# A change to a kernel

A Trainium2 kernel in raw Bass. Each change is traced through the code before it is run; then its result is given, and at the end why.

## The inputs

From the reference program:

~~~python
D_MODEL = 1024
BATCH = 1
SEQ = 512
DEPTH = 1
GRID_W = 64
CTX_LEN = 256
HEAD_DIM = 64
N_Q_HEADS = 8
N_KV_HEADS = 2
Q_PER_KV = N_Q_HEADS // N_KV_HEADS
ATTN_WIDTH = N_Q_HEADS * HEAD_DIM
KV_WIDTH = N_KV_HEADS * HEAD_DIM
WINDOW = 128
BLOCK = 128
ROPE_BASE = 10000.0
ROPE_PAIRS = HEAD_DIM // 4
CONV_WIDTH = D_MODEL // 2
CONV_K = 3
PEER_HEADS = 8
PEER_KEY_DIM = 256
PEER_N_KEYS = 128
PEER_N_EXPERTS = PEER_N_KEYS * PEER_N_KEYS
PEER_TOPK = 16
PEER_CHUNK = 128
N_MOD = 6
EPS = 1e-6
NEG_INF = -1e30
PROJ_SIZES = (ATTN_WIDTH, KV_WIDTH, KV_WIDTH, CONV_WIDTH, CONV_WIDTH, CONV_WIDTH, D_MODEL, D_MODEL)
PROJ_WIDTH = sum(PROJ_SIZES)
PROJ_SPLITS = tuple(int(s) for s in np.cumsum(PROJ_SIZES)[:-1])
KV_START = ATTN_WIDTH
KV_END = ATTN_WIDTH + 2 * KV_WIDTH
DEPTH_2 = 2
CHUNK = 64
N_MIXERS = 2
MLSTM_HEADS = 4
MLSTM_DK = 128
MLSTM_DV = 256
CONV_W = 4
POOL_WINDOWS = (2, 4, 8, 16)
POOL_GROUPS = 4
POOL_GW = D_MODEL // POOL_GROUPS
MEM_LEN = 256
XATTN_HEADS = 4
def setup_inputs(seed=0):
    out = dict(first_inputs(seed))
    for name, value in second_inputs(seed + 1).items():
        if name != "x":
            out[name + "_2"] = value
    return out
def setup_inputs(seed=0):
    import zlib
    import numpy as np
    out = dict(_drawn_inputs(seed))
    spreads = {}
    factors = {'attn_sink': 8.0,
     'final_g': 2.722,
     'mlstm_norm_g_2': 137.648,
     'pool_scale_2': 62.54,
     'mlp_b1_2': 8.0,
     'mlp_b2_2': 6.344}
    for name, (base, spread) in spreads.items():
        noise = np.random.default_rng([zlib.crc32(name.encode()), seed]).standard_normal(out[name].shape)
        drawn = base * np.exp(spread * noise) if base else spread * noise
        out[name] = jnp.asarray(drawn.astype(out[name].dtype))
    for name, factor in factors.items():
        out[name] = (out[name] * factor).astype(out[name].dtype)
    return out
~~~

## The kernel

This version passes the check below. Parts that the changes do not touch are left out, as marked.

~~~python
from contextlib import ExitStack
import concourse.bass as bass
from concourse import mybir
import numpy as np
ALU = mybir.AluOpType
ACT = mybir.ActivationFunctionType
AX = mybir.AxisListType
F32 = mybir.dt.float32
F32R = mybir.dt.float32r
U32 = mybir.dt.uint32
P = 128
D = 1024
KB = D // P
T = 512
TT = T // P
# ... lines 16 to 26 left out
PICKS = 128
UNIT = 32
NPICKS = T // P * PICKS
UNITS = NPICKS // UNIT
EARLY = NPICKS // 2
MEM_AT, MEM_EVERY = 96, 8
H = T // 2
# ... lines 34 to 49 left out
for _name, _n in (("ident", P), ("ones", P), ("perm", P), ("iota", P), ("utri", P), ("band", 3 * P), ("cos", T),
                  ("sin", T), ("cnt", 4 * 16),
                  ("pair", 64)):
# ... lines 53 to 101 left out
    for half in range(2):
# ... lines 103 to 114 left out
SECTIONS, DONE, NTILES = plan()
DIRECT = range(SECTIONS["memk"][0], SECTIONS["lstm1"][0])
# ... lines 117 to 122 left out
def out_banks():
    first, last = SECTIONS["lstm0"][1], SECTIONS["lstm1"][1]
# ... lines 125 to 128 left out
BACK_RING = 4
# ... lines 130 to 139 left out
def back_places():
    lstm, core, lout, xq, xo, mlp, pool, xq3, xo3, mlp3 = (
        SECTIONS[name][0] for name in ("lstm1", "core1", "lout1", "xq2", "xo2", "mlp2", "pool1", "xq3", "xo3", "mlp3"))
# ... lines 143 to 175 left out
def last_tiles():
    at, last = -1, []
    for kind, count in DONE:
        at = count - 1 if kind == "tile" else at
# ... lines 180 to 185 stand in the diff
               "xo1": 1.2}
    names = list(weights) + ["lstm1"]
    length = {n: weights[a] for a, b in zip(names, names[1:]) for n in range(SECTIONS[a][0], SECTIONS[b][0])}
    gaps = {SECTIONS["lout0"][0] + 7: 3.5, SECTIONS["pool0"][0] + 1: 3.5, SECTIONS["mlp0"][0] + 63: 8,
# ... lines 190 to 228 left out
    before, uses, last = [], [], {}
# ... lines 230 to 236 left out
def on_dve(p):
    return 336 <= p < 462 and p // 2 % 2 == 1 and p % PICKS < PICKS - 4
ON_PE = [sum(not on_dve(q) for q in range(p)) for p in range(NPICKS + 1)]
ON_DVE = [p - ON_PE[p] for p in range(NPICKS + 1)]
TOP_AT = {u: 2 + 16 * (u - 1) for u in range(1, UNITS)}
TOP_UNIT = {at: u for u, at in TOP_AT.items()}
N3 = 6
SEMAPHORES = (
    "tile_done", "early_done", "bank_free0", "bank_free1", "bank_free2", "bank_free3", "w_loaded0", "w_loaded1",
    "w_loaded2", "w_loaded3", "w_split", "consts_in", "tables_in", "vecs_in", "ctx_in", "conds_in", "mod_dot", "mod_in0",
    "mod_in1", "mod_in2", "mod_in3", "x_in", "mod_used", "stored",
    "zeros_set", "w_upper", "values_turned", "values_copied", "summed", "stats_read",
# ... lines 249 to 255 stand in the diff
    "rows_ready", "decay_turned", "floor_read", "max_spread", "lstm_weighted",
    "qk_ready", "head_rms_read", "decay_copied", "decay_arg", "floor_spread",
    "head_squares", "head_rms", "lstm_split", "pool_split", "back_loaded0", "back_loaded1", "back_loaded2", "back_loaded3",
    "back_free0", "back_free1", "back_done", "back_start", "back_hidden", "x_scores_read", "x_scores", "x_probs", "x_turned_copied",
    "x_turned", "split9", "split10",
    "split11", "split13", "split14", "hidden_split", "squared", "inverse_ready",
    "root_ready", "mean_spread", "inverse_spread", "scaled", "affine_done", "mod_ready", "shift_ready", "attn_exp",
    "conv_in", "best_ready", "best_exp", "mem_in", "peer_added",
# ... lines 264 to 266 left out
def build(nc, a, out):
    ctx = ExitStack()
    with ctx:
# ... lines 270 to 272 left out
        def sem(name):
            return sems[name]
# ... lines 275 to 279 left out
        xres = sb("xres", [P, KB, T])
# ... lines 281 to 301 left out
        back_w = placed("back_w", [P, BACK_RING, 1024], split_at)
# ... lines 303 to 305 left out
        psum = ctx.enter_context(nc.psum_tensor("psum", [P, 8, 512], F32))
        def const(name, rows=P):
            at, n = _CONST[name]
            return consts[0:rows, at:at + n]
        def vec(name, j, rows=P):
            return vecs[0:rows, _VEC[name][0] + j:_VEC[name][0] + j + 1]
# ... lines 312 to 314 left out
        ident, ones = const("ident"), const("ones")
# ... lines 316 to 331 left out
        v_tok = tiles_of(6912, TT, P)
# ... lines 333 to 341 left out
        scores_all = tiles_of(0, TT, HP, KEYS)
# ... lines 343 to 345 left out
        tokens = work[:, :, :].rearrange("p k t -> p (k t)").rearrange("p (t d) -> p t d", t=TT)
        diags = [flat_acc[:, 512:768].rearrange("p (a n) -> p a n", a=2),
                 consts[:, _CONST["perm"][0]:_CONST["perm"][0] + 256].rearrange("p (a n) -> p a n", a=4)]
        def diag(p):
            return diags[0][:, p % 2, :] if p < EARLY else diags[1][:, ON_PE[p] % 4, :]
        spare = const("band")
        top_v, top_i, top_f = (spare[:, 64 * j:64 * j + 64] for j in range(3))
        inner, gelus, weights = (spare[:, 192 + 64 * j:256 + 64 * j] for j in range(3))
        bests = [const("perm")[:, 32 * j:32 * j + 32] for j in range(4)]
        rank = const("iota")[:, 0:TOPK]
        shifts, totals = small[:, 44:46], small[:, 46:48]
        indices = const("cos").bitcast(U32)
        gates = const("sin")
# ... lines 359 to 361 left out
        def peer_tokens(t, r, half):
            place = slots[SLOT[PICKS * t + PICKS - 1]][:, r * D:(r + 1) * D]
            return place[:, half * T:(half + 1) * T]
# ... lines 365 to 373 left out
        lv = tiles_of(4096, TT, D)
        row_sum = lk[:, :, H:T]
# ... lines 376 to 380 left out
        frow, mrow = const("cos", 4)[:, 0:H], const("sin", 4)[:, 0:H]
# ... lines 382 to 387 left out
        def unit(u):
            m, g, qt = u // 8, u // 4 % 2, u % 4
            return m, g, qt, max(0, qt - 1), min(TT - 1, qt + 1)
        def bank(b):
            return psum[:, b, :]
# ... lines 393 to 403 stand in the diff
            return SECTIONS[f"conv{i}"][1]
        def attn_product(u):
            if u < 10:
                return SECTIONS[f"conv{u + 2}"][1] + 1
            return SECTIONS["gates"][1] + GATE_OUTS.index(("value", u))
# ... lines 409 to 420 left out
        back_loaded = [sem(f"back_loaded{s}") for s in range(BACK_RING)]
        back_free = [sem(f"back_free{q}") for q in range(2)]
        back_done = sem("back_done")
        def wait_back_read(eng, p):
            eng.wait_ge(back_free[p % 2], BACK_READS[p])
# ... lines 426 to 435 left out
        def wait_bank(eng, o, shift=0):
            if OUT_TURN[o]:
                eng.wait_ge(bank_free[OUT_BANK[o]], OUT_TURN[o] + shift)
# ... lines 439 to 450 left out
        def mix_window(eng, step, k, half, pad, y, done):
            w = WINDOWS[k // 2]
            x, tail = xres[:, k, H * half:H * half + H], ptail[:, k, :]
            step(eng.tensor_tensor(pad[:, 0, 17:], x[:, 1:H], x[:, 0:H - 1], ALU.add))
            step(eng.tensor_tensor(pad[:, 0, 16:17], x[:, 0:1], tail[:, 15:16], ALU.add))
            step(eng.tensor_tensor(pad[:, 0, 1:16], tail[:, 1:16], tail[:, 0:15], ALU.add))
            step.settle()
            at, shift = 0, 2
            while shift < w:
                step(eng.tensor_tensor(pad[:, 1 - at, shift:], pad[:, at, shift:], pad[:, at, 0:16 + H - shift],
                                       ALU.add))
# ... lines 462 to 479 left out
        def _(sp):
            sp.dma_start(xres[:, :, :], a["xT"].rearrange("(k p) t -> p k t", p=P)).then_inc(sem("x_in"), 16)
# ... lines 482 to 521 left out
            def load_back(j):
                if j >= BACK_RING:
                    sp.wait_ge(back_done, j - BACK_RING + 1)
                sp.dma_start(back_w[:, j % BACK_RING, :], a["back"][j]).then_inc(back_loaded[j % BACK_RING], 16)
            for slot in (0, 1):
                last = max(p for p in range(NPICKS) if SLOT[p] == slot)
                assert not on_dve(last) and last < NPICKS - 1
                sp.wait_ge(sem("pick_used"), ON_PE[last] + 1)
# ... lines 530 to 539 left out
            for half in range(2):
                for k in range(KB):
                    sp.wait_ge(sem("affine_done"), 8 * (3 + 2 * N3 + half) + k + 1)
# ... lines 543 to 546 left out
        def _(pool):
# ... lines 548 to 550 left out
            def gather(p):
# ... lines 552 to 556 left out
                elif q is None and slot == 10:
                    pool.wait_ge(sem("tokens_copied"), 2 * TT)
# ... lines 559 to 568 left out
            def slot_left(q):
                if q % PICKS == PICKS - 1:
                    pool.wait_ge(sem("peer_turned"), 2 * (q // PICKS) + 2)
                elif on_dve(q):
                    pool.wait_ge(sem("pick_added"), ON_DVE[q] + 1)
                else:
                    pool.wait_ge(sem("pick_used"), ON_PE[q] + 1)
# ... lines 576 to 579 left out
            pool.wait_ge(sem("affine_done"), 8 * ni + 1)
            step(pool.memset(ppad_odd[:, :, 0:16], 0.0))
            step.settle()
            for k in POOL_ODD:
                pool.wait_ge(sem("affine_done"), 8 * ni + k + 1)
                mix_window(pool, step, k, 1, ppad_odd, y_h[:, k, :], sem("odd_pooled"))
        @block.tensor
        def _(pe):
# ... lines 588 to 685 left out
            def product_of_x(n, o):
                wait_tile(pe, n)
                wait_bank(pe, o)
                feature_product(out_bank(o), n % RING, XH, XL, range(KB), last_sem=early_done)
            def product_of_context(n, o, ready=None):
                wait_bank(pe, o)
                feature_product(out_bank(o)[:, 0:CT], n % RING, CH, CL, range(KB), ready=ready, last_sem=tile_done)
# ... lines 693 to 713 left out
            def attn_scores(u):
                m, g, qt, lo, hi = unit(u)
                rows = slice(64 * g, 64 * g + 64)
                if u:
                    pe.wait_ge(sem("scores_read"), u)
                qs = q_rope[rows, m, qt * P:(qt + 1) * P]
                for j, kt in enumerate(range(lo, hi + 1)):
                    pe.matmul(wide(4, 640)[:, j * P:(j + 1) * P], qs, k_rope[rows, kt * P:(kt + 1) * P],
                              start=True, stop=True)
                nl = hi - lo + 1
                for j in range(2):
                    c = (nl + j) * P
                    mm = pe.matmul(wide(4, 640)[:, c:c + P], qs, k_ctx[rows, j * P:(j + 1) * P], start=True, stop=True)
                mm.then_inc(sem("scores_ready"), 1)
            def attn_turn(u):
# ... lines 729 to 733 left out
                for j in range(nk):
                    mm = pe.transpose(wide(6, 640)[:, j * P:(j + 1) * P], probs[:, u % 2, j * P:(j + 1) * P], ident)
                mm.then_inc(sem("turned"), 1)
            def attn_values(u):
                m, g, qt, lo, hi = unit(u)
                rows = slice(64 * g, 64 * g + 64)
# ... lines 740 to 742 left out
                for j, kt in enumerate(list(range(lo, hi + 1)) + [0, 1]):
                    vs = (v_tok[:, kt, 64 * g:64 * g + 64] if j < hi - lo + 1 else v_ctx[:, kt, 64 * g:64 * g + 64])
                    mm = pe.matmul(out_bank(o)[rows, 0:P], vs, probsT[:, j * P:(j + 1) * P],
# ... lines 746 to 765 left out
            for i in range(GATES):
                wait_tile(pe, n + i)
                wait_bank(pe, gate_out(i))
                dst, s, begun = out_bank(gate_out(i)), (n + i) % RING, 0
# ... lines 770 to 783 left out
            for m in range(KB):
                wait_tile(pe, n + m)
                for j, done in ((0, early_done), (1, tile_done)):
                    wait_bank(pe, o + 2 * m + j)
                    feature_product(out_bank(o + 2 * m + j), (n + m) % RING, YH, YL, range(4 * j, 4 * j + 4),
# ... lines 789 to 795 left out
            def key_scores(m):
# ... lines 797 to 801 left out
                for t in range(TT):
# ... lines 803 to 826 left out
            def expert_sum(p):
# ... lines 828 to 831 left out
                t, c = p // PICKS, p % PICKS
                if c == 0:
                    pe.wait_ge(sem("peer_added"), 8 * t) if t else pe.wait_ge(sem("tokens_copied"), 2 * TT)
                if p == 0:
                    pe.wait_ge(sem("key_scores_copied"), HP)
                pe.wait_ge(sem("diagonal"), p + 1)
                v = slots[SLOT[p]][:, D:2 * D]
                for half in range(2):
                    mm = pe.matmul(bank(6 + half), diag(p), v[:, half * T:(half + 1) * T], start=(c == 0),
                                   stop=(c == PICKS - 1))
                mm.then_inc(sem("pick_used"), 1)
            def expert_pair(p):
                t, c = p // PICKS, p % PICKS
                if c == 1 and peer_bank(t - 1) == 6:
                    pe.wait_ge(sem("peer_added"), 8 * t)
                pe.wait_ge(sem("diagonal"), ON_PE[p] + 1)
                for half in range(2):
                    for q in (p - 1, p):
                        for r in range(2):
                            rows = slice(64 * r, 64 * r + 64)
                            to = 64 * (r ^ (q % 2))
                            mm = pe.matmul(psum[to:to + 64, 4 + 2 * r + half, :], diag(q)[rows, :],
                                           slots[SLOT[q]][rows, D + half * T:D + (half + 1) * T], start=(c == 1),
                                           stop=(c == PICKS - 1))
                        if half:
# ... lines 857 to 864 stand in the diff
                    for k in range(4):
                        f = slice(k * P, (k + 1) * P)
                        if t < TT // 2:
                            mm = pe.transpose(bank(peer_bank(t) + half)[:, f], peer_tokens(t, 0, half)[:, f], ident)
# ... lines 869 to 878 stand in the diff
                if m >= 2:
                    pe.wait_ge(sem("values_copied"), turned + m - 1)
                turn_values(src[:, m % 2, :], tiles, bank(at + m % 2))
            n, o = SECTIONS["memk"]
            for p in range(EARLY):
                expert_sum(p)
                if p % PICKS == PICKS - 1:
                    turn_peer(p // PICKS)
# ... lines 887 to 895 left out
            def sum_picks(n, more=0):
                nonlocal summed
                while summed < min(picks_by(n) + more, picks_by(n, True)):
                    expert_sum(summed)
                    if summed % PICKS == PICKS - 1:
                        turn_peer(summed // PICKS)
                    summed += 1
                back_tiles(n)
            backed = 0
            def back_tile(j):
# ... lines 906 to 913 stand in the diff
                if kind:
                    pe.wait_ge(sem("back_hidden"), 8 * (f // 8 + 1))
                for k in range(KB):
# ... lines 917 to 927 stand in the diff
                return (XHH, XLH) if half else (lambda k: xres[:, k, 0:H], None)
            def y_of(half):
                return (YHH, YLH) if half else (lambda k: y_h[:, k, :], None)
            def gap_picks(section):
# ... lines 932 to 935 left out
                sum_picks(n)
            def half_linear_group(half, n, outs, ni):
                ready = (sem(f"split{ni}"), 0) if half else (sem("affine_done"), 8 * ni)
                linear_group(n, outs, ready, *x_of(half), H)
# ... lines 940 to 945 stand in the diff
                    half_linear(n + m, o + m, x_of(half))
                    if m > 9:
                        turn_copied(m - 10, o + 9, wh, HT, turned, side(half))
                turn_copied(7, o + 9, wh, HT, turned, side(half))
                pe.wait_ge(sem("values_copied"), turned + 8)
                pe.wait_ge(sem("rows_ready"), half + 1)
                for t in range(HT):
                    mm = pe.transpose(bank(side(half))[:, 4 * t:4 * t + 4], arow[:, t * P:(t + 1) * P],
                                      const("ident", 4)[:, 0:4])
                mm.then_inc(sem("decay_turned"), 1)
            def half_lstm_core(half):
# ... lines 957 to 971 left out
                for h in range(4):
                    oo = o + (firsts + 5) * h
                    pick = const("ident", 4)[:, h:h + 1].broadcast_to((4, P))
# ... lines 975 to 982 left out
                    for j in range(firsts):
                        wait_bank(pe, oo + j)
                        for st in range(HT * j, HT * j + HT):
                            c = s_cols(half, st)
                            mm = pe.matmul(out_bank(oo + j)[:, H * (st % HT) + c:H * (st % HT) + H],
# ... lines 988 to 997 left out
                    for st in range(sts):
                        c = slice(s_cols(half, st), H)
                        mm = pe.matmul(out_bank(oo + firsts + 2)[:, c], ones, wh[:, 4 + st, c], start=(st == 0),
# ... lines 1001 to 1005 left out
                    for j in range(2):
                        vo = oo + firsts + 3 + j
                        wait_bank(pe, vo)
                        for st in range(sts):
                            c = slice(s_cols(half, st), H)
                            f = (2 * h + j) * P
                            mm = pe.matmul(out_bank(vo)[:, c], lv[:, st, f:f + P], wh[:, 4 + st, c],
# ... lines 1013 to 1015 left out
                def lstm_out(m, ks):
# ... lines 1017 to 1020 left out
                    dst, s = out_bank(o + m)[:, 0:H], (n + m) % RING
# ... lines 1022 to 1045 left out
            def half_cross(half, layer):
# ... lines 1047 to 1058 left out
                def x_turn(h):
                    for t in range(HT):
# ... lines 1061 to 1063 left out
                        for j in range(2):
                            mm = pe.transpose(bank(side(half) + 1)[:, H * j + t * P:H * j + (t + 1) * P],
                                              xp_h[:, t, j * P:(j + 1) * P], ident)
                        mm.then_inc(sem("x_turned"), 1)
                def x_values(h):
# ... lines 1069 to 1071 left out
                    for j in range(2):
                        for mt in range(2):
                            f = (2 * h + j) * P
                            mm = pe.matmul(out_bank(oo)[:, j * H:(j + 1) * H], mv[:, mt, f:f + P], xpT_h[:, mt, :],
# ... lines 1076 to 1078 left out
                half_linear_group(half, n, range(o, o + group), 4 + N3 * half + 3 * layer)
# ... lines 1080 to 1188 left out
        def _(act):
            step = Steps(act, "act_step")
            def upper_after(n, turn=0):
# ... lines 1192 to 1195 left out
                if n == DIRECT.stop:
                    act.wait_ge(sem("pick_used"), ON_PE[SPLIT_PICKS])
                    act.wait_ge(sem("pick_added"), ON_DVE[SPLIT_PICKS])
# ... lines 1199 to 1216 left out
            def affine(ni, scale, bias, dst, cols=T, last=None, between=None, order=range(KB), w=work):
                for i, k in enumerate(order):
# ... lines 1219 to 1224 left out
                    act.activation(to, src, ACT.Identity, scale=scale(k), bias=b)\
                        .then_inc(sem("affine_done") if last is None else last, 1)
# ... lines 1227 to 1241 left out
            act.activation(cond_row, cond_rows[0], ACT.Copy).then_inc(sem("cond_ready"), 1)
# ... lines 1243 to 1271 left out
            def copy_values():
                act.wait_ge(sem("values_turned"), 1)
                act.activation(v_tok.rearrange("p t n -> p (t n)"), bank(7), ACT.Copy).then_inc(sem("values_copied"), 1)
                act.wait_ge(sem("values_turned"), 2)
                act.activation(v_ctx.rearrange("p t n -> p (t n)"), bank(6)[:, 0:CT], ACT.Copy)\
# ... lines 1277 to 1287 left out
            def attn_copy(u):
# ... lines 1289 to 1293 left out
                act.activation(probsT[:, 0:w], wide(6, 640)[:, 0:w], ACT.Copy).then_inc(sem("turned_copied"), 1)
# ... lines 1295 to 1328 left out
            squares(2, lambda k: xres[:, k, :], ready=lambda k: wait_read(act, SECTIONS["mix"][1] + k),
# ... lines 1330 to 1335 left out
            def scores_copy(m):
                act.wait_ge(sem("key_scores"), m + 1)
                act.activation(scores_all[:, :, m, :], bank(6).rearrange("p (t n) -> p t n", t=TT), ACT.Copy)\
                    .then_inc(sem("key_scores_copied"), 1)
            def tokens_copy(t):
                for half in range(2):
                    i = 2 * t + half
                    act.wait_ge(sem("tokens_turned"), i + 1)
                    act.activation(tokens[:, t, half * T:(half + 1) * T], bank(4 + half), ACT.Copy)\
# ... lines 1345 to 1366 left out
            def expert_weight(p):
                c = p % (2 * UNIT)
                act.wait_ge(sem("dotted"), p + 1)
# ... lines 1370 to 1373 left out
                act.activation(weights[:, c:c + 1], gelus[:, c:c + 1], ACT.Copy, scale=gates[:, p:p + 1])\
                    .then_inc(sem("weighed"), 1)
                if not on_dve(p):
                    act.wait_ge(sem("weighed"), p + 1)
                    if 2 <= p < EARLY:
                        act.wait_ge(sem("pick_used"), p - 1)
                    elif p >= EARLY + 4:
                        act.wait_ge(sem("pick_used"), ON_PE[p] - 3)
                    act.activation(diag(p), ident if p < EARLY else const("pair"), ACT.Copy, scale=weights[:, c:c + 1])\
                        .then_inc(sem("diagonal"), 1)
                if p - 7 in TOP_UNIT:
                    gates_exp(TOP_UNIT[p - 7])
# ... lines 1386 to 1394 stand in the diff
                               bank(at + m % 2)[:, 0:tiles * P].rearrange("p (t n) -> p t n", t=tiles), ACT.Copy)\
                    .then_inc(sem("values_copied"), 1)
            n, o = SECTIONS["memk"]
            gates_exp(0)
            for p in range(EARLY):
                expert_weight(p)
                if p % PICKS == PICKS - 1:
                    peer_copy(p // PICKS)
# ... lines 1403 to 1414 left out
            def weigh_pick(count):
                nonlocal weighted
                for _ in range(count):
                    expert_weight(weighted)
                    if weighted % PICKS == PICKS - 1:
                        peer_copy(weighted // PICKS)
# ... lines 1421 to 1424 left out
            def back_relu(p):
                if BACK_KIND[2 * p][0]:
                    return
                act.wait_ge(back_done, 2 * p + 2)
                for j in (2 * p, 2 * p + 1):
# ... lines 1430 to 1432 left out
                    act.activation(wb[:, 6 + f % 2, :], back_out(j), ACT.Relu, bias=vec("b1", 32 + f))\
# ... lines 1434 to 1444 left out
            def half_product(o):
# ... lines 1446 to 1448 left out
                return out_bank(o)
            def half_copy(dst, o, cols=H, func=ACT.Copy, **more):
# ... lines 1451 to 1459 left out
            def half_post_norm(half, ni, j, ready, n, also):
                cols = slice(H * half, H * half + H)
# ... lines 1462 to 1471 left out
                affine(ni, lambda k: vec("ln_g", 8 * j + k), lambda k: vec("ln_b", 8 * j + k),
                       lambda k: xres[:, k, cols], H, w=wh,
                       between=between)
            def half_lstm_in(half):
                n, o = SECTIONS[f"lstm{half}"]
                ni, turned = 3 + N3 * half, 10 + 8 * half
                cols = slice(H * half, H * half + H)
                added = 8 * (HT * half + HT - 1)
                def ready(k):
                    if half == 0:
                        weigh_pick(2 if k == 0 else 1)
                    act.wait_ge(sem("peer_added"), added + k + 1)
                squares(ni, lambda k: xres[:, k, cols], H, ready=ready, w=wh)
                weigh_picks(n - 1, True)
                root(ni, H)
                affine(ni, lambda k: vec("final", k), None, lambda k: xres[:, k, cols], H, w=wh)
# ... lines 1488 to 1493 left out
                for m in range(8):
# ... lines 1495 to 1498 left out
                    if half:
                        act.activation(acc_b[:, m, :], xres[:, m, 0:H], ACT.Identity, scale=ALPHA, bias=vec("b2", 8 + m))\
# ... lines 1501 to 1507 left out
                step(act.activation(irow, out_bank(o + 8)[0:4, 0:H], ACT.Identity, bias=vecs[0:4, gb:gb + 1]))
                free(act.activation(frow, out_bank(o + 8)[32:36, 0:H], ACT.Identity,
# ... lines 1510 to 1587 left out
            def back_norm(n):
# ... lines 1589 to 1597 left out
                if 33 <= at < 49 and at % 2:
                    k = (at - 33) // 2
                    act.wait_ge(sem("scaled"), 8 * ni + k + 1)
                    act.activation(xres[:, k, 0:H], wb[:, 2 + k % 2, :], ACT.Identity, scale=vec("ln_g", 40 + k),
                                   bias=vec("ln_b", 40 + k)).then_inc(sem("affine_done"), 1)
            def half_mlp(e):
# ... lines 1604 to 1607 left out
                act.wait_ge(sem("affine_done"), 8 * (ni + 1))
# ... lines 1609 to 1655 left out
        def _(dve):
# ... lines 1657 to 1704 left out
            def normalise(ni, src, cols=T, mean=False, at=None, w=work):
                def centre(k):
                    step(dve.tensor_tensor(src(k), src(k), bank(norm_bank(ni))[:, 0:cols], ALU.subtract))
                if mean:
                    dve.wait_ge(sem("mean_spread"), ni - 3 if ni < 3 + N3 else ni - 4)
# ... lines 1710 to 1713 left out
                def scale(k):
# ... lines 1715 to 1717 left out
                    if k >= 2:
                        dve.wait_ge(sem("affine_done"), 8 * ni + k - 1)
# ... lines 1720 to 1722 left out
            def norm_out(ni, scale, out_tile, hi, lo, between=None):
                scale(0)
                for k in range(KB):
                    if k + 1 < KB:
                        scale(k + 1)
                    dve.wait_ge(sem("affine_done"), 8 * ni + k + 1)
# ... lines 1729 to 1802 left out
            for i in range(5):
# ... lines 1804 to 1809 left out
                dve.tensor_tensor(dst, work[:, 2, :], work[:, 3, :], ALU.add).then_inc(sem("rotated"), 1)
# ... lines 1811 to 1849 left out
            def attn_split(u):
                m, g, qt, lo, hi = unit(u)
                rows = slice(64 * g, 64 * g + 64)
# ... lines 1853 to 1866 left out
            for i in range(12):
# ... lines 1868 to 1883 left out
                if i % 3 == 2:
# ... lines 1885 to 1887 left out
                    free(dve.tensor_tensor(y, out_bank(o), y, ALU.mult), o)
# ... lines 1889 to 1894 left out
            step(dve.tensor_tensor(later, later, vecr("b_mod")[:, 16:48].unsqueeze(2), ALU.add))
# ... lines 1896 to 1904 left out
            for m in range(KB):
                for j, t in ((0, acc[:, m, :]), (1, gv[:, m, :])):
                    wait_read(dve, gate_out(2 * m + j))
                    wait_product(dve, o + 2 * m + j)
                    free(dve.scalar_tensor_tensor(t, t, 1.0, out_bank(o + 2 * m + j), ALU.add, ALU.mult), o + 2 * m + j)
                    wait_read(dve, o + 2 * m + j)
                step(dve.tensor_tensor(acc[:, m, :], acc[:, m, :], gv[:, m, :], ALU.add))
# ... lines 1912 to 1915 left out
            for k in range(KB):
                wait_product(dve, o + k)
                free(dve.scalar_tensor_tensor(xres[:, k, :], out_bank(o + k), mod[:, 16 + k, 0:1], xres[:, k, :],
                                              ALU.mult, ALU.add), o + k)
# ... lines 1920 to 1925 left out
            norm_out(2, normalise(2, lambda k: xres[:, k, :]), lambda k: work[:, k % 2, :],
# ... lines 1927 to 1930 left out
            def top16(values, rank, rows, src):
                for half in range(2):
                    c = slice(8 * half, 8 * half + 8)
                    for r in range(rows):
                        step(dve.max(values[:, r, c], src[:, r, :]))
                    step.settle()
                    for r in range(rows):
                        step(dve.max_index(rank[:, r, c], values[:, r, c], src[:, r, :]))
                    step.settle()
                    if half == 0:
                        for r in range(rows):
                            step(dve.match_replace(src[:, r, :], values[:, r, c], src[:, r, :], LOWEST))
                        step.settle()
            def top_keys(u, pair):
                t, first = u // 4, 4 * (u % 4) + 2 * pair
                c = slice(32 * pair, 32 * pair + 32)
# ... lines 1947 to 1951 left out
            def top_pairs(u, h):
                best, best_pos, _, _ = bests
                cand = cands[:, 256 * h:256 * h + 256]
                c = slice(16 * h, 16 * h + 16)
                step(dve.tensor_tensor(cand.rearrange("p (a b) -> p a b", a=TOPK),
                                       v[:, h, 0, :].unsqueeze(2).broadcast_to((P, TOPK, TOPK)),
                                       v[:, h, 1, :].unsqueeze(1).broadcast_to((P, TOPK, TOPK)), ALU.add))
# ... lines 1959 to 1963 left out
            def pick_experts(u, s):
# ... lines 1965 to 1982 left out
                step(dve.tensor_reduce(top_v[:, 32 * s:32 * s + 32], look3, AX.X, ALU.add))
                step.settle()
                if s:
                    step(dve.scalar_tensor_tensor(top_v[:, 0:32], top_v[:, 0:32], float(KEYS), top_v[:, 32:64],
                                                  ALU.mult, ALU.add))
# ... lines 1988 to 1999 left out
            def expert_dot(p):
# ... lines 2001 to 2003 left out
                if p == 0:
                    dve.wait_ge(sem("tokens_copied"), 2 * TT)
                else:
                    dve.wait_ge(sem("dotted"), p)
                if p >= 2 * UNIT:
                    dve.wait_ge(sem("gelu_ready"), p - 2 * UNIT + 1)
                dve.scalar_tensor_tensor(u, u, 1.0, tokens[:, p // PICKS, :], ALU.mult, ALU.mult,
                                         accum_out=inner[:, c:c + 1]).then_inc(sem("dotted"), 1)
# ... lines 2012 to 2019 left out
                        pick_gates(u)
            def add_row(p):
                c = p % (2 * UNIT)
                row = slots[SLOT[p]][:, D:2 * D].rearrange("p (a n) -> p a n", n=H)
# ... lines 2024 to 2035 stand in the diff
                        dve.wait_ge(sem("peer_turned"), 2 * t + k // 4 + 1)
                    x = xres[:, k, t * P:(t + 1) * P]
                    dve.scalar_tensor_tensor(x, bank(peer_bank(t) + k // 4)[:, (k % 4) * P:(k % 4 + 1) * P],
                                             mod[:, 40 + k, 0:1], x, ALU.mult, ALU.add)\
                        .then_inc(sem("peer_added"), 1)
            dve.tensor_copy(identr, ident).then_inc(sem("ident_ready"), 1)
# ... lines 2042 to 2057 left out
            for p in range(EARLY):
# ... lines 2059 to 2061 left out
                    lower_after(first_tile("memk") + m)
                if p == PICKS + 1:
                    add_peer(0)
            dotted = EARLY
            def dot_pick(count):
# ... lines 2067 to 2072 stand in the diff
            def dot_picks(n):
                dot_pick(max(0, min(picks_by(n + 1), picks_by(n) + 2) - dotted))
            def dot_gap(n):
                dot_pick(max(0, min(NPICKS, picks_by(n, True) + 2) - dotted))
            collected = 0
            def back_collect(p):
# ... lines 2079 to 2082 left out
                dve.wait_ge(back_done, 2 * p + 2)
# ... lines 2084 to 2088 left out
                dve.tensor_tensor(two, two, bank(6 + p % 2), ALU.add).then_inc(back_free[p % 2], 1)
# ... lines 2090 to 2094 left out
            def back_norm(n):
                nonlocal back_scale
                ni, at = 3 + 2 * N3, n - BACK_NORM
# ... lines 2098 to 2109 left out
            def half_product(o):
# ... lines 2111 to 2113 left out
                return out_bank(o)
# ... lines 2115 to 2118 left out
            def half_residual(half, ni, n, o):
                cols = slice(H * half, H * half + H)
                for k in range(KB):
                    src = half_product(o + k)
                    free(dve.scalar_tensor_tensor(acc_h[:, k, :], xres[:, k, cols], ALPHA, src[:, 0:H], ALU.mult,
                                                  ALU.add), o + k)
# ... lines 2125 to 2129 left out
                add_square(ni, KB - 1, H, wh)
                step.settle()
            def dot_to(p):
                dot_pick(max(0, min(NPICKS, p) - dotted))
            def half_post_norm(half, ni, n):
# ... lines 2135 to 2140 stand in the diff
                    back_collects(back_before(n + 0.2))
                dot_to(first + min(2, more))
                normal = normalise(ni, lambda k: acc_h[:, k, :], H, mean=True, w=wh)
                def scale(k):
                    normal(k)
# ... lines 2146 to 2148 left out
                if ni == 6 + N3 * half:
                    pool_mixer(half, ni, scale)
                elif half == 0 or ni == 4 + 2 * N3:
                    for k in range(KB):
                        scale(k)
                else:
                    norm_out(ni, scale, lambda k: xres[:, k, cols], lambda k: xhi_h[:, k, :], lambda k: xlo_h[:, k, :])
            def pool_mixer(half, ni, scale):
# ... lines 2157 to 2163 left out
                for k in range(KB):
                    if not (half and k in POOL_ODD):
                        dve.wait_ge(sem("affine_done"), 8 * ni + k + 1)
# ... lines 2167 to 2171 left out
            def half_lstm_in(half):
                n, o = SECTIONS[f"lstm{half}"]
                ni = 3 + N3 * half
                cols = slice(H * half, H * half + H)
                if half == 0:
                    dot_pick(4)
                else:
                    add_peer(TT - 1)
# ... lines 2180 to 2184 left out
                scale = normalise(ni, lambda k: xres[:, k, cols], H, w=wh)
                if half:
                    norm_out(ni, scale, lambda k: xres[:, k, cols], lambda k: xhi_h[:, k, :], lambda k: xlo_h[:, k, :])
# ... lines 2188 to 2193 left out
                for m in range(8):
# ... lines 2195 to 2205 left out
                    for tap in (1, 2, 3):
                        ins = dve.scalar_tensor_tensor(y, lraw[:, m % 2, tap:tap + H], vec("mconv", 8 * tap + m), y,
                                                       ALU.mult, ALU.add)
# ... lines 2209 to 2219 left out
                step(dve.tensor_tensor_scan(frow, const("ones", 4)[:, 0:1].broadcast_to((4, H)), arow, 0.0, ALU.mult,
                                            ALU.add))
                step.settle()
                if half:
                    step(dve.tensor_scalar(frow, frow, carry[:, 0:1], None, ALU.add))
# ... lines 2225 to 2236 left out
                step(dve.tensor_tensor(frow, frow, mrow, ALU.add))
# ... lines 2238 to 2245 left out
            def half_lstm_core(half):
# ... lines 2247 to 2249 left out
                def head_stats(h):
                    st = stats[0][:, 0:HT]
                    dve.wait_ge(sem("head_rms"), 4 * half + h + 1)
                    dve.tensor_scalar(st, bank(side(half))[:, 0:HT], 1.0 / 256, LN_EPS, ALU.mult, ALU.add)\
# ... lines 2254 to 2271 left out
                for h in range(4):
# ... lines 2273 to 2275 left out
                    def decay_arg(st):
# ... lines 2277 to 2279 left out
                        dve.tensor_scalar(wh[:, 2 + i % 2, c], bank(side(half))[:, c], acol[:, 4 * st + h:4 * st + h + 1], 0.0,
                                          ALU.add, ALU.min).then_inc(sem("decay_arg"), 1)
# ... lines 2282 to 2444 left out
            def half_pool(half):
# ... lines 2446 to 2448 left out
                for k in range(KB):
# ... lines 2450 to 2452 left out
                    dve.scalar_tensor_tensor(acc_h[:, k, :], xres[:, k, cols], ALPHA, acc_h[:, k, :], ALU.mult,
                                             ALU.add).then_inc(sem("pool_added"), 1)
# ... lines 2455 to 2471 left out
def shape_constants():
    parts = {"ident": np.eye(P), "ones": np.ones((P, P)), "iota": np.tile(np.arange(P), (P, 1))}
# ... lines 2474 to 2482 left out
    before = np.where(r[None, :] >= r[:, None], 0.0, NEG)
    after = np.where(r[None, :] <= r[:, None], 0.0, NEG)
# ... lines 2485 to 2492 left out
    parts["pair"] = np.tile(np.eye(64), (2, 1))
# ... lines 2494 to 2529 left out
    for half in range(2):
# ... lines 2531 to 2576 left out
~~~

## The check

Each version is built for the chip and then run in the instruction-level simulator with its race detector on. The run must end, and the outputs must be finite and agree with the reference within bounds. A version can fail by a data race, a semaphore race, a deadlock, NaN or inf, wrong values, a read of memory that it has not written, or a refusal by the build. The simulator fills memory that was never written with NaN and refuses most reads of bytes that still belong to an earlier tile.

## Change 1, to the kernel above

~~~diff
--- before.py
+++ after.py
@@ -180,6 +180,7 @@
         last.append(at)
     return last
 LAST_TILE = last_tiles()
+SECOND_OUT = SECTIONS["lstm1"][1] + 3
 def pick_ends():
     first, last = SECTIONS["lstm0"][0], SECTIONS["lstm1"][0]
     weights = {"lstm0": 1.7, "core0": 2.4, "lout0": 1.2, "xq0": 1.6, "xo0": 1.2, "mlp0": 0.95, "pool0": 2.0, "xq1": 1.7,
@@ -249,7 +250,7 @@
     "sums_ready", "cond_ready", "split1", "split0", "rotated", "swapped", "scores_read", "scores_ready",
     "probs_ready", "turned_copied", "turned", "conv_split", "merge_split", "keys_in", "key_scores_copied",
     "key_scores", "split2", "tokens_turned", "tokens_copied", "picked", "gates_ready", "dotted", "gelu_ready", "weighed",
-    "diagonal", "pick_used", "pick_added", "peer_copied", "peer_turned", "experts_in0", "experts_in1", "experts_in2",
+    "diagonal", "pick_used", "pick_added", "peer_copied", "peer_merged", "peer_turned", "experts_in0", "experts_in1", "experts_in2",
     "experts_in3", "experts_in4", "experts_in5", "experts_in6", "experts_in7", "experts_in8", "experts_in9", "experts_in10", "experts_in11",
     "experts_in12", "experts_in13", "experts_in14", "experts_in15",
     "ident_ready",
@@ -393,11 +394,13 @@
         def out_bank(o):
             return bank(OUT_BANK[o])
         def back_out(j):
+            if j == 1:
+                return out_bank(SECOND_OUT)[:, 0:H]
             return psum[:, 6 + j // 2 % 2, j % 2 * H:j % 2 * H + H]
         def side(half):
             return 2 if half == 0 else 4
         def peer_bank(t):
-            return 2 if t in (1, 2) else 6
+            return (6, 2, 2, 4)[t]
         def norm_bank(ni):
             return 2 if 3 <= ni < 3 + N3 else 4
         def conv_out(i):
@@ -857,8 +860,8 @@
                             mm.then_inc(sem("pick_used"), 1)
             def turn_peer(t):
                 if t >= TT // 2:
-                    pe.wait_ge(sem("pick_added"), ON_DVE[PICKS * t + PICKS])
                     pe.wait_ge(sem("peer_copied"), 4 * t)
+                    pe.wait_ge(sem("peer_merged"), 4 * (t - 1))
                 for half in range(2):
                     if t < TT // 2:
                         pe.wait_ge(sem("peer_copied"), 2 * t + half + 1)
@@ -869,10 +872,8 @@
                             continue
                         for r in range(2):
                             c = k * P + 64 * r
-                            pe.matmul(bank(peer_bank(t) + half)[:, c:c + 64], peer_tokens(t, r, half)[:, f], const("pair"),
-                                      start=True, stop=False)
-                            mm = pe.matmul(bank(peer_bank(t) + half)[:, c:c + 64], row_sum[:, 2 * half + k // 2, k % 2 * P:k % 2 * P + P],
-                                           ident[:, 64 * r:64 * r + 64], start=False, stop=True)
+                            mm = pe.matmul(bank(peer_bank(t) + half)[:, c:c + 64], peer_tokens(t, r, half)[:, f],
+                                           const("pair"), start=True, stop=True)
                     mm.then_inc(sem("peer_turned"), 1)
             def turn_copied(m, o, src, tiles, turned, at=4):
                 wait_read(pe, o + m)
@@ -906,8 +907,7 @@
                 kind, f = BACK_KIND[j]
                 s = j % BACK_RING
                 if j == 0:
-                    pe.wait_ge(sem("affine_done"), 8 * (3 + N3))
-                    pe.wait_ge(sem("peer_added"), 8 * TT)
+                    return back_first()
                 pe.wait_ge(back_loaded[s], 16 * (j // BACK_RING + 1))
                 if j >= 4 and j % 2 == 0:
                     wait_back_read(pe, j // 2 - 2)
@@ -917,11 +917,24 @@
                     x = back_y[:, (8 * (f // 8) + k) % BACK_HELD, :] if kind else xres[:, k, 0:H]
                     mm = pe.matmul(back_out(j), back_w[:, s, k * P:(k + 1) * P], x, start=(k == 0), stop=(k == KB - 1))
                 mm.then_inc(back_done, 1)
+            def back_first():
+                pe.wait_ge(sem("peer_copied"), 4 * (TT - 1))
+                pe.wait_ge(sem("peer_merged"), 4 * (TT - 2))
+                wait_bank(pe, SECOND_OUT)
+                for j in range(2):
+                    pe.wait_ge(back_loaded[j], 16)
+                for k in range(KB):
+                    pe.wait_ge(sem("affine_done"), 8 * (2 + N3) + k + 1)
+                    for j in range(2):
+                        mm = pe.matmul(back_out(j), back_w[:, j, k * P:(k + 1) * P], xres[:, k, 0:H], start=(k == 0),
+                                       stop=(k == KB - 1))
+                        if k == KB - 1:
+                            mm.then_inc(back_done, 1)
             def back_tiles(at):
                 nonlocal backed
                 while backed < back_by(at):
                     back_tile(backed)
-                    backed += 1
+                    backed += 1 + (backed == 0)
             XHH, XLH = (lambda k: xhi_h[:, k, :]), (lambda k: xlo_h[:, k, :])
             YHH, YLH = (lambda k: yhi_h[:, k, :]), (lambda k: ylo_h[:, k, :])
             def x_of(half):
@@ -940,6 +953,8 @@
             def half_lstm_in(half):
                 n, o = SECTIONS[f"lstm{half}"]
                 turned = 10 + 8 * half
+                if half:
+                    wait_back_read(pe, 0)
                 half_linear_group(half, n, range(o, o + 2), 3 + N3 * half)
                 sum_picks(n + 1)
                 for m in range(2, 17):
@@ -1386,9 +1401,11 @@
             def peer_copy(t):
                 act.wait_ge(sem("pick_used"), ON_PE[PICKS * (t + 1)])
                 for r in range(1 if t < TT // 2 else 2):
+                    rows = slice(0, P) if t < TT // 2 else slice(64 * (1 - r), 64 * (1 - r) + 64)
                     for half in range(2):
                         src = bank(6 + half) if t < TT // 2 else bank(4 + 2 * r + half)
-                        act.activation(peer_tokens(t, r, half), src, ACT.Copy).then_inc(sem("peer_copied"), 1)
+                        act.activation(peer_tokens(t, r, half)[rows, :], src[rows, :], ACT.Copy)\
+                            .then_inc(sem("peer_copied"), 1)
             def turn_back(m, dst, tiles, turned, at=4):
                 act.wait_ge(sem("values_turned"), turned + m + 1)
                 act.activation(dst[:, :, m * P:(m + 1) * P],
@@ -2024,12 +2041,22 @@
                 dve.wait_ge(sem("weighed"), p + 1)
                 if not any(on_dve(q) for q in range(p - p % PICKS, p)):
                     if p >= 3 * PICKS:
-                        dve.wait_ge(sem("peer_turned"), 6)
+                        dve.wait_ge(sem("peer_merged"), 4)
                     ins = dve.tensor_scalar(row_sum, row, weights[:, c:c + 1], None, ALU.mult)
                 else:
                     dve.wait_ge(sem("pick_added"), ON_DVE[p])
                     ins = dve.scalar_tensor_tensor(row_sum, row, weights[:, c:c + 1], row_sum, ALU.mult, ALU.add)
                 ins.then_inc(sem("pick_added"), 1)
+            def merge_rows(t):
+                dve.wait_ge(sem("pick_used"), ON_PE[PICKS * (t + 1)])
+                dve.wait_ge(sem("pick_added"), ON_DVE[PICKS * (t + 1)])
+                for half in range(2):
+                    for r in range(2):
+                        rows = slice(64 * r, 64 * r + 64)
+                        dve.tensor_tensor(peer_tokens(t, r, half)[rows, :].rearrange("p (a n) -> p a n", n=H),
+                                          bank(4 + 2 * r + half)[rows, :].rearrange("p (a n) -> p a n", n=H),
+                                          row_sum[rows, 2 * half:2 * half + 2, :], ALU.add)\
+                            .then_inc(sem("peer_merged"), 1)
             def add_peer(t):
                 for k in range(KB):
                     if k % 4 == 0:
@@ -2067,6 +2094,8 @@
                 nonlocal dotted
                 for _ in range(count):
                     expert_dot(dotted)
+                    if dotted == 3 * PICKS:
+                        merge_rows(2)
                     if dotted % PICKS == 3:
                         add_peer(dotted // PICKS - 1)
                     dotted += 1
@@ -2135,6 +2164,8 @@
                 cols = slice(H * half, H * half + H)
                 first, more = picks_by(n) + 2, picks_by(n, True) - picks_by(n)
                 dot_to(first + min(1, more))
+                if ni == 2 + N3:
+                    merge_rows(TT - 1)
                 statistics(ni, LN_EPS, H, mean=True)
                 lower_after(n)
                 if half:
~~~

### Trace

1. The hunks, in order.
   - `SECOND_OUT = SECTIONS["lstm1"][1] + 3`: an output index.
   - Semaphore `peer_merged`.
   - `back_out(1)` moves from bank 6 to `out_bank(SECOND_OUT)[:, 0:H]`; `peer_bank(3)` moves from 6 to 4.
   - `turn_peer` drops its `pick_added` wait, gains `peer_merged`, and loses the `row_sum` matmul.
   - `back_first` replaces tile 0's path and issues tiles 0 and 1; `backed` goes 0 to 2.
   - `half_lstm_in(1)` on PE gains `wait_back_read(pe, 0)`.
   - `peer_copy` copies 64 rows per (r, half) for t>=2.
   - `add_row` waits on `peer_merged` 4; `merge_rows` is new.
   - `merge_rows(2)` is called after dot 384, `merge_rows(3)` in `half_post_norm` at `ni == 8`.

2. Arithmetic of the merge. `expert_pair` writes `psum[to:to + 64, 4 + 2 * r + half, :]` with `to = 64 * (r ^ (q % 2))`.
   - For r=0, banks 4 and 5 hold tokens 0..63: even picks in rows 0..63, odd picks in rows 64..127.
   - For r=1, banks 6 and 7 hold tokens 64..127: even picks in rows 64..127, odd picks in rows 0..63.
   - `merge_rows` takes rows `64r..64r+63`, the even part, and adds `row_sum` on those same partitions, which are those same tokens.
   - `peer_copy` takes rows `64*(1-r)..`, the odd part. Together all 128 rows of each piece of `peer_tokens` are written.
   - The matmul with `pair` adds row m and row m+64, so even + odd + `row_sum` results, once each. The old `ident` product is replaced exactly.

3. Shapes and legality. `peer_tokens(t, r, half)[rows, :]` is [64, 512], viewed as [64, 2, 256]; `row_sum[rows, 2*half:2*half+2, :]` is [64, 2, 256]. One input is PSUM and one SBUF, as the Trainium skill's PSUM page requires of VectorE (at most one PSUM tensor input). Start partitions agree.

4. Do DVE and ACT collide in banks 4..7? Both start after the same `pick_used` value. In bank 4, DVE reads rows 0..63 and ACT rows 64..127; in bank 6 it is the reverse. The PSUM page of the Trainium skill says different 32-partition quadrants of one bank may be accessed at once. Their SBUF writes are on disjoint partitions too. No collision here.

5. Counts. `peer_copied` adds 2, 2, 4, 4: 8 after t=2, 12 after t=3, so `4 * t` holds. `peer_merged` adds 4 per t from t=2: `4 * (t - 1)` is 4, then 8. `back_first` waits 12 and 8. These are full totals on single-engine semaphores.

6. Reuse of the accumulators and `row_sum`. Pair 385 starts banks 4..7 again; PE issues it after `turn_peer(2)`, which waited for copies 8 and merges 4. The first `add_row` of t=3 waits `peer_merged` 4, and PE no longer reads `row_sum`. `merge_rows` waits `pick_added` through `ON_DVE[PICKS * (t + 1)]`, which replaces the removed PE wait. The slot of pick 383 is overwritten only after `pick_used` covers its last matmul and is re-gathered after `peer_turned` 6.

7. Bank 4 for t=3. `turn_peer(3)` writes banks 4 and 5 after merge and copy have read them. `add_peer(3)` reads them in `half_lstm_in(1)`. Can the ni=9 statistics, with `norm_bank(9) = 4`, write bank 4 first? ACT's squares wait `peer_added` 24+k+1, so a PE sum starting at k=0 would strike a bank that DVE still reads. DVE, however, issues all of `add_peer(TT - 1)` before its later work in that function, and the printed `add_square(ni, KB - 1, ...)` followed by `settle` in the residual indicates that squares are gathered on DVE before PE sums them. For lstm1 those lines (2180-2184) are left out. The half-0 norms use bank 2 and `side(0)` is 2, so no half-0 norm or `side(0)` product touches banks 4 and 5.

8. Back tiles 0 and 1. The two groups are interleaved over k, each with `start` at k=0. In one bank the second start would clear the first's written bits, but tile 0 is in bank 6 and tile 1 in an output bank. Bank 6 was last read by copies and merges, all waited for, so dropping `peer_added` 32 is sound now that t=3 turns in bank 4. `affine_done` 64+k+1 is the k-th affine of ni=8, which writes `xres[:, k, 0:H]` in order `range(KB)`. For half 0, `norm_out` is not taken; that value is final. `back_done` goes 1, 2, and the relu waits 2 and reads through `back_out(j)`.

9. The output bank. `wait_bank(pe, SECOND_OUT)` orders it after its earlier output reader, and `wait_back_read(pe, 0)` precedes any lstm1 product, so o+3 cannot overwrite tile 1 before its read. `OUT_BANK` is left out; it would have to avoid bank 2, which the ni=8 normalise reads. Nothing printed puts it there.

10. Can `wait_back_read(pe, 0)` come before `back_first` on PE? The old waits at j=0 for `affine_done` 72 and `peer_added` 32 would be redundant after the lstm1 linear group, whose `split9` readiness follows from them. That points to issue in the gap before lstm1. The placement and ACT's relu position are left out, so this is likely, not proved.

11. Deadlock at t=2. DVE waits after dot 384 for PE's pick 383. Dots needed for pick 383 are already issued. The printed bound `min(picks_by(n + 1), picks_by(n) + 2)` could put DVE one tile ahead: with `picks_by(n)` at 383, PE sums pick 383 at tile n+1. PE needs a free bank and ACT's weight to get there. `add_row` for 378 and 379 must be issued by then, and the exclusion `p % PICKS < PICKS - 4` gives that margin. The exact schedule is left out.

12. Deadlock at t=3. `merge_rows(3)` needs pick 511 summed before PE work that depends on ni=8 statistics, and `turn_peer(3)` must not precede the last xo1 products that DVE's residual needs. `dot_to(first + min(1, more))` just before it dots up to `picks_by(n) + 2` plus at most one. The schedule ends at lstm1, so the last pick falling at the final xo1 tile fits. Were it in a later gap, or earlier than the last product, the engines would hang. Lines 190-228 and 932-935 are left out, so no cycle is shown.

13. Forecast. Arithmetic, counts, banks and reuse all close on printed lines. The riskiest access is `turn_peer(3)` into bank 4, closed by `peer_copied` 12 and `peer_merged` 8. The residual risk is a hang from the pick schedule around `merge_rows` or the new `wait_back_read`. A pass is the likelier result, with deadlock next.

Verdict before the run: it passes the check (chance of passing: 66 in 100).

### Result

The version passed the check. It also gave the right result on a Trainium2 chip.

## Why change 1 passed

A near version failed with a data race:

~~~text
PsumBankConflict: PSUM bank conflict (core 0): Activation READ(psum) and the earlier PE WRITE(psum) both use PSUM bank 6, partitions 0-31, and nothing orders them: the earlier instruction is PE instruction #5065 and engine Activation is only synchronized with PE instructions through #5057.
Prior Instruction I-9181 :  PE Matmult out=[dt.float32@psum_set+3328:[[4096, 128], [1, 256]]] in=[dt.float32@xres_set+3584:[[4096, 128], [1, 256]], dt.float32@back_w_57_set+2944:[[4096, 128], [1, 128]]] start_tensor_calc=False stop_tensor_calc=True tile_size=(128, 128) tile_position=(0, 0)  update:S[back_done]++1
[cut]
~~~

From that version to this one:

~~~diff
--- before.py
+++ after.py
@@ -181,4 +181,5 @@
     return last
 LAST_TILE = last_tiles()
+SECOND_OUT = SECTIONS["lstm1"][1] + 3
 def pick_ends():
     first, last = SECTIONS["lstm0"][0], SECTIONS["lstm1"][0]
@@ -394,5 +395,6 @@
             return bank(OUT_BANK[o])
         def back_out(j):
-            j = (0, 2, 1, 3)[j] if j < 4 else j
+            if j == 1:
+                return out_bank(SECOND_OUT)[:, 0:H]
             return psum[:, 6 + j // 2 % 2, j % 2 * H:j % 2 * H + H]
         def side(half):
@@ -910,6 +912,4 @@
                 if j >= 4 and j % 2 == 0:
                     wait_back_read(pe, j // 2 - 2)
-                if j == 4:
-                    wait_back_read(pe, 1)
                 if kind:
                     pe.wait_ge(sem("back_hidden"), 8 * (f // 8 + 1))
@@ -921,4 +921,5 @@
                 pe.wait_ge(sem("peer_copied"), 4 * (TT - 1))
                 pe.wait_ge(sem("peer_merged"), 4 * (TT - 2))
+                wait_bank(pe, SECOND_OUT)
                 for j in range(2):
                     pe.wait_ge(back_loaded[j], 16)
@@ -953,4 +954,6 @@
                 n, o = SECTIONS[f"lstm{half}"]
                 turned = 10 + 8 * half
+                if half:
+                    wait_back_read(pe, 0)
                 half_linear_group(half, n, range(o, o + 2), 3 + N3 * half)
                 sum_picks(n + 1)
~~~

The weak place is the first pair of back tiles: PE interleaves tiles 0 and 1 over k, so each needs its own bank, yet PE may start tile 2 while ACT still reads the pair.

The near version mapped `j = (0, 2, 1, 3)[j]`, which puts tiles 0 and 2 in bank 6 and tiles 1 and 3 in bank 7. `wait_back_read` starts only at `j >= 4`. ACT's relu waits `back_done` for 2, the last matmuls of tiles 0 and 1, and by the message ACT is only synchronized through #5057. #5065, eight later, is the last matmul of tile 2: output 3328 is 6*512+256 (bank 6, second half), `xres` offset 3584 is k=7, and the weight offset fits ring slot 2. The message does not print the ACT instruction; the relu of tile 0 is likely.

Here `return out_bank(SECOND_OUT)[:, 0:H]` moves only tile 1. Tiles 2 and 3 go to bank 7, and tile 4 returns to bank 6 after `wait_back_read(pe, 0)`. The borrowed bank is guarded by `wait_bank(pe, SECOND_OUT)` before and `wait_back_read(pe, 0)` after.

The rule is the PSUM skill page's: two engines may not touch one bank and quadrant at once, even at disjoint columns. The message applies it by bank and partitions, and does not mention columns.

The trace in hindsight. The forecast was right. Steps 8 and 9 decided it: separate banks for the interleaved groups, and waits around the borrowed bank. Step 8 stops at tiles 0 and 1; it does not ask where tiles 2 and 3 land while ACT reads the pair, which is where the near version broke. The recount agrees: `peer_copied` 8 and 12, `peer_merged` 4 and 8, `affine_done` 64+k+1, last DVE picks of t=2 378 and 379. Steps 7, 9, 10, 11 and 12 rested partly on left-out lines. The pass settles, for the simulator, the doubts about bank 4, `OUT_BANK`, the placement of `back_first` and both pick-schedule hangs. The chip run gave the right result too.

To carry over. When PSUM output tiles are remapped to other banks, list the bank of each following tile and check that any write sharing a bank and quadrant with an unfinished read waits for that read, even at disjoint columns.
